# A change to a kernel

A Trainium2 kernel in Tile. Each change is traced through the code before it is run; then its result is given, and at the end why.

## The inputs

From the reference program:

~~~python
D_MODEL = 1024
BATCH = 1
SEQ = 512
DEPTH = 2
GRID_W = 64
CTX_LEN = 256
N_MOD = 9
D_FF = 2816
EPS = 1e-6
S5_WIDTH = D_MODEL // 2
S5_GROUP = 16
S5_GROUPS = S5_WIDTH // S5_GROUP
S5_STATE = 64
POOL_WINDOWS = (2, 4, 8, 16)
POOL_WIDTH = D_MODEL - S5_WIDTH
POOL_GROUP = POOL_WIDTH // len(POOL_WINDOWS)
EVEN_MIX_WIDTH = S5_WIDTH + POOL_WIDTH
GDN_HEADS = 8
GDN_HEAD_DIM = D_MODEL // GDN_HEADS
GDN_WIDTH = GDN_HEADS * GDN_HEAD_DIM
GDN_CONV = 7
GDN_CHUNK = 64
GDN_IN_WIDTH = 4 * GDN_WIDTH + 4 * GDN_HEADS
N_EVEN = (DEPTH + 1) // 2
N_ODD = DEPTH // 2
kernel_name = 'hybrid_s5_pool_gdn_diffusion_block'
~~~

The reference program's inputs, by name, type and shape:

~~~text
x: float32 [1, 512, 1024]
c: float32 [1, 1024]
ctx: float32 [1, 256, 1024]
c_ctx: float32 [1024]
w_mod: float32 [2, 1024, 9216]
b_mod: float32 [2, 9216]
norm_g: float32 [2, 3, 1024]
ffn1_w13: float32 [2, 1024, 5632]
ffn1_w2: float32 [2, 2816, 1024]
ffn2_w13: float32 [2, 1024, 5632]
ffn2_w2: float32 [2, 2816, 1024]
ev_w_in: float32 [1, 1024, 1024]
s5_lambda_re: float32 [1, 2, 32, 64]
s5_lambda_im: float32 [1, 2, 32, 64]
s5_log_step: float32 [1, 2, 32]
s5_b_re: float32 [1, 32, 64, 16]
s5_b_im: float32 [1, 32, 64, 16]
s5_c_re: float32 [1, 32, 16, 64]
s5_c_im: float32 [1, 32, 16, 64]
s5_d: float32 [1, 512]
s5_w_glu: float32 [1, 512, 512]
s5_b_glu: float32 [1, 512]
pool_w: float32 [1, 4, 128, 128]
pool_scale: float32 [1, 512]
ev_w_out: float32 [1, 1024, 1024]
gdn_w_in: float32 [1, 1024, 4128]
gdn_conv_w: float32 [1, 7, 3072]
gdn_a_log: float32 [1, 2, 8]
gdn_dt_bias: float32 [1, 2, 8]
gdn_norm_g: float32 [1, 128]
gdn_w_out: float32 [1, 1024, 1024]
final_norm_g: float32 [1024]
~~~

## The kernel

This version passes the check below. Parts that the changes do not touch are left out, as marked.

~~~python
from contextlib import ExitStack
import numpy as np
import concourse.bass as bass
import concourse.tile as tile
from concourse import mybir
from concourse._compat import with_exitstack
F32 = mybir.dt.float32
F32R = mybir.dt.float32r
BF16 = mybir.dt.bfloat16
I32 = mybir.dt.int32
AF = mybir.ActivationFunctionType
ALU = mybir.AluOpType
PSUM = bass.MemoryType.PSUM
P = 128
D = 1024
KD = 8
NX = 512
NC = 256
NT = NX + NC
# ... lines 20 to 30 left out
V_EYE = V_S5D + 4
V_GNG = V_EYE + 16
V_CONV = V_GNG + 1
V_END = V_CONV + 168
NB = 96
NBX = 64
ORDER_F = list(range(NBX, NB)) + list(range(NBX))
ORDER_B = list(range(NB - 1, NBX - 1, -1)) + list(range(NBX - 1, -1, -1))
# ... lines 39 to 45 left out
class Kern:
    def __init__(self, ctx, tc, A):
        self.ctx, self.tc, self.A = ctx, tc, A
# ... lines 49 to 51 left out
        self.const = ctx.enter_context(tc.tile_pool(name="const", bufs=1))
# ... lines 53 to 55 left out
    def dump(self, name, t):
        if name in self.A:
            self.nc.sync.dma_start(self.A[name], t)
# ... lines 59 to 67 left out
    def sps(self):
        return self.dps(1)
# ... lines 70 to 72 left out
        self.order = order
# ... lines 74 to 112 left out
    def split(self, hi, lo, src):
        self.nc.scalar.activation(hi, src, AF.Copy)
        self.nc.vector.tensor_sub(lo, src, hi.bitcast(F32))
    def rsqrt(self, pool, s, shape):
        nc = self.nc
        r = pool.tile(shape, F32, name="rsq_r", tag="rsq_r" + str(shape), bufs=2)
        a = pool.tile(shape, F32, name="rsq_a", tag="rsq_a" + str(shape), bufs=2)
        nc.vector.tensor_scalar(r.bitcast(I32), s.bitcast(I32), 1, None, op0=ALU.logical_shift_right)
        nc.vector.tensor_scalar(r.bitcast(I32), r.bitcast(I32), -1.0, float(0x5F3759DF), op0=ALU.mult, op1=ALU.add)
        for _ in range(3):
            nc.vector.scalar_tensor_tensor(a, r, -0.5, r, op0=ALU.mult, op1=ALU.mult)
            nc.vector.tensor_mul(a, a, s)
            nc.vector.scalar_tensor_tensor(r, a, 1.5, r, op0=ALU.add, op1=ALU.mult)
        return r
    def setup(self):
        nc, c, A = self.nc, self.const, self.A
        self.vecs = c.tile([P, V_END], F32, name="vecs")
        nc.scalar.dma_start(self.vecs, A["vecs"])
        self.ident = c.tile([P, P], F32, name="ident")
        nc.scalar.dma_start(self.ident, A["ident"])
        self.ones = c.tile([P, P], F32, name="ones")
        nc.vector.memset(self.ones, 1.0)
        self.xs = ExitStack()
        self.xT = self.xs.enter_context(self.tc.tile_pool(name="xT", bufs=1, side="right")).tile([P, KD, NT], F32, name="xT")
        self.modv = [c.tile([P, 72, 2], F32, name=f"modv{l}") for l in range(2)]
        self.normA = c.tile([P, 2, 3, 2, KD], F32, name="normA")
# ... lines 139 to 145 stand in the diff
        nc, A = self.nc, self.A
        nc.scalar.dma_start(self.xT[:, :, XS], A["x"])
        nc.scalar.dma_start(self.xT[:, :, CS], A["ctx"])
    def mod_item(self, mp, cbc, layer, j, streams=(0, 1)):
        nc = self.nc
        w = mp.tile([P, D], F32, name=f"wm{layer}_{j}", tag="wm", bufs=2)
        nc.gpsimd.dma_start(w, self.A["wmod"][layer, j])
        for s in streams:
            scr = mp.tile([P, D], BF16, name="mscr", tag="mscr", bufs=1)
            nc.vector.scalar_tensor_tensor(scr, w, 1.0, cbc[:, s], op0=ALU.mult, op1=ALU.mult,
                                           accum_out=self.modv[layer][:, j, s:s + 1])
    def mod_finish(self, layer, k, streams=(0, 1)):
        nc = self.nc
        n, r = divmod(k, 3)
        for s in streams:
            m = self.modv[layer][:, 8 * k:8 * k + 8, s]
            nc.vector.tensor_add(m, m, self.vecs[:, V_BMOD + layer * 72 + 8 * k:V_BMOD + layer * 72 + 8 * k + 8])
            if r == 1:
                g = self.vecs[:, V_NG + (layer * 3 + n) * 8:V_NG + (layer * 3 + n) * 8 + 8]
# ... lines 165 to 167 left out
    def mod_gen(self, layer, ks, streams=lambda k: (0, 1)):
        nc, A = self.nc, self.A
        with self.tc.tile_pool(name=f"mod{layer}{ks[0]}", bufs=1, side="right") as mp:
# ... lines 171 to 196 left out
        q = self.work.tile([P, 512], F32, name="sq", tag="sq")
        nc.scalar.activation(q[:, :n], self.xT[:, d, s], AF.Square)
        nc.vector.tensor_add(self.sqsum[:, s], self.sqsum[:, s], q[:, :n])
    def norm_r(self, s):
# ... lines 201 to 203 left out
        st = self.psum()
# ... lines 205 to 216 left out
    def norm_apply(self, rb, d, s, layer, n, h=None):
# ... lines 218 to 220 left out
        t = self.work.tile([P, 512], F32, name="nt", tag="nt")
        nc.vector.tensor_mul(t[:, :w], self.xT[:, d, s], rb[:, :w])
        u = t
        nc.scalar.activation(u[:, :w], t[:, :w], AF.Identity, bias=self.modv[layer][:, 24 * n + d, si:si + 1],
                             scale=self.normA[:, layer, n, si, d:d + 1])
# ... lines 226 to 318 left out
    def s5_const(self):
        nc, A, tc = self.nc, self.A, self.tc
# ... lines 321 to 325 left out
        V = nc.vector
        with tc.tile_pool(name="s5a", bufs=1, side="right") as sp:
# ... lines 328 to 374 left out
            sn, cs = t32(), t32()
# ... lines 376 to 401 left out
            sq = [lbc]
# ... lines 403 to 431 left out
            for kind in range(2):
# ... lines 433 to 437 left out
                if kind == 0:
# ... lines 439 to 441 left out
                    zo, f0, f1 = z5(zz[0]), wide(f[:, 0]), wide(f[:, 1])
# ... lines 443 to 454 left out
                for e in range(ne):
                    cur = zz[e % 2]
                    for d in range(2):
                        slot = e if d == 0 else ne - 1 - e
# ... lines 459 to 463 left out
        with tc.tile_pool(name="s5b", bufs=1, side="right") as sp:
            for k in range(4):
# ... lines 466 to 472 left out
                for d in range(2):
                    for h in range(2):
                        rs = slice(64 * h, 64 * h + 64)
# ... lines 476 to 507 left out
    def proj_tile(self, src, j):
        w = self.slab(src, j)
        px, pc = self.psum(), self.psum()
# ... lines 511 to 532 left out
    def mixer0(self):
        nc, A, tc = self.nc, self.A, self.tc
        V = nc.vector
# ... lines 536 to 546 left out
        def proj(j):
            px, pc = self.proj_tile("evin", j)
# ... lines 549 to 570 left out
        def S(m):
# ... lines 572 to 609 left out
        lx = late.enter_context(tc.tile_pool(name="m0x", bufs=1))
        X = lx.tile([P, 2, NB, 2, 16], F32, name="X")
# ... lines 612 to 615 left out
        def rec():
            f0, b0 = ORDER_F[0], ORDER_B[0]
# ... lines 618 to 626 left out
        R = rec()
# ... lines 628 to 630 left out
        with tc.tile_pool(name="m0p", bufs=1) as bp:
            yb = (bp.tile([P, 4, NT], F32R, name="ybh"), bp.tile([P, 4, NT], F32R, name="ybl"))
            PN, Q = {}, {}
# ... lines 634 to 646 left out
            def pool_b(j):
# ... lines 648 to 653 left out
                pc = self.psum()
# ... lines 655 to 661 left out
            def pool_c(j):
                px, pc = self.psum(), self.psum()
# ... lines 664 to 686 left out
        with tc.tile_pool(name="m0o", bufs=1) as op:
# ... lines 688 to 690 left out
            G = {}
            def Y(m):
# ... lines 693 to 699 left out
                gt = op.tile([NB, 8, 8, 16], F32, name=f"G{m}", tag="G", bufs=1)
                for h in range(2):
                    py = self.psum()
                    for i in range(4):
# ... lines 704 to 707 left out
                        rs = slice(64 * g2, 64 * g2 + 64)
# ... lines 709 to 729 left out
            for j in range(2):
                w = self.slab("glu", j)
                for i in range(2):
                    m = 2 * j + i
                    px, pc = self.psum(), self.psum()
                    for s, acc in ((XS, px), (CS, pc[:, :NC])):
                        for k in range(4):
                            self.mm3(acc, w, 4 * i + k, gs, (slice(None), k, s), k == 0, k == 3)
                    sg = op.tile([P, NT], F32, name=f"sg{m}", tag="sg", bufs=1)
                    b = self.vecs[:, V_BGLU + m:V_BGLU + m + 1]
                    nc.scalar.activation(sg[:, XS], px, AF.Sigmoid, bias=b)
                    nc.scalar.activation(sg[:, CS], pc[:, :NC], AF.Sigmoid, bias=b)
                    V.tensor_mul(sg, sg, gT[:, m])
                    self.split(ya[0][:, m], ya[1][:, m], sg)
# ... lines 744 to 748 left out
    def mixer1(self):
        nc, A, tc = self.nc, self.A, self.tc
        V = nc.vector
        es = ExitStack()
        cp = es.enter_context(tc.tile_pool(name="g1c", bufs=1, side="right"))
        hpes = ExitStack()
# ... lines 755 to 770 stand in the diff
            for s, acc in ((XS, px),) + (((CS, pc[:, :NC]),) if with_ctx else ()):
                for k in range(KD):
                    self.mm3(acc, w, k, self.h, (slice(None), k, s), k == 0, k == KD - 1)
                    if k % 2 == 1 or s.start == 0:
                        yield None
# ... lines 776 to 784 stand in the diff
            z = cp.tile([P, 2, 8, 6], F32, name="gz")
            b = cp.tile([P, 2, 8, 6], F32, name="gb")
            pt = self.sps()
            for c in range(6):
                nc.tensor.transpose(pt[:, c * 32:(c + 1) * 32], ab[:, c * P:(c + 1) * P], self.ident[:32, :32])
            pv = pt[:, :192].rearrange("p (c k n) -> p k n c", c=6, k=2)
# ... lines 791 to 808 stand in the diff
            nc.scalar.activation(al, row[:, 1], AF.Exp)
            V.scalar_tensor_tensor(gat.rearrange("p d h c -> p (d h) c"), u.rearrange("p d h c -> p (d h) c"), -1.0,
                                   al[:, :, None].to_broadcast([P, 16, 6]), op0=ALU.mult, op1=ALU.mult)
            pt = self.sps()
            for d in range(2):
                g = gat[:, d].rearrange("p h c -> p (h c)")
                nc.tensor.matmul(pt[:, d * 48:d * 48 + 48], tri[:, d], g, start=True, stop=True)
                nc.tensor.matmul(pt[:, 96 + d * 48:96 + d * 48 + 48], tri[:, 3 - d], g, start=True, stop=True)
                nc.tensor.matmul(pt[:, 192 + d * 48:192 + d * 48 + 48], self.ones, g, start=True, stop=True)
# ... lines 818 to 850 stand in the diff
                    nc.tensor.transpose(pt[:, c * P:(c + 1) * P], kT[:, (c0 + c) * P:(c0 + c + 1) * P], self.ident)
# ... lines 852 to 1009 stand in the diff
                        V.scalar_tensor_tensor(O[:, c], po[:, :P], R["sG"][:, d, c:c + 1], O[:, c],
                                               op0=ALU.mult, op1=ALU.add)
                    V.scalar_tensor_tensor(O[:, c], pa[:, :P], R["sg"][:, c:c + 1], O[:, c], op0=ALU.mult, op1=ALU.add)
# ... lines 1013 to 1021 stand in the diff
            V.tensor_mul(O, O, r[:, :, None].to_broadcast([P, 4, P]))
            yield
# ... lines 1024 to 1062 stand in the diff
                if o is None:
                    step()
                else:
                    out = o
# ... lines 1067 to 1096 stand in the diff
        self.xT = self.xs.enter_context(tc.tile_pool(name="xT1", bufs=1)).tile([P, KD, NX], F32, name="xT1")
        nc.sync.dma_start(self.xT, self.xspill)
# ... lines 1099 to 1105 stand in the diff
                for k in range(8):
                    self.mm3(acc, w, k, oT, (slice(None), k, slice(None)), k == 0, k == 7)
                V.scalar_tensor_tensor(self.xT[:, j, XS], acc, self.gate[:, 1, 1, 0, j:j + 1], self.xT[:, j, XS],
                                       op0=ALU.mult, op1=ALU.add)
                self.sq_add(j, XS)
                self.slab_done()
        es.close()
    def final_norm(self):
        nc = self.nc
        rb = self.norm_r(XS)
        for d in range(KD):
            t = self.work.tile([P, 512], F32, name="nt", tag="nt")
            u = t
            nc.vector.tensor_mul(t, self.xT[:, d, XS], rb)
            nc.scalar.activation(u, t, AF.Identity, scale=self.vecs[:, V_FG + d:V_FG + d + 1])
            nc.sync.dma_start(self.A["out"][d], u)
# ... lines 1122 to 1127 left out
        self.xs.close()
        self.ps.close()
    def body(self, until):
        tc = self.tc
        self.psum_pools(8)
        self.setup()
        self.load_x()
# ... lines 1135 to 1141 stand in the diff
        for s in (XS, CS):
            for d in range(KD):
                self.sq_add(d, s)
        self.start_stream(order)
        self.new_h()
        self.norm(XS, 0, 0)
        self.norm(CS, 0, 0)
# ... lines 1149 to 1156 left out
        if until == 1:
            self.nc.sync.dma_start(self.A["dbg"], self.xT)
# ... lines 1159 to 1212 left out
def pack(inputs):
# ... lines 1214 to 1243 left out
    out["s5p"] = np.stack([gp(I["s5_lambda_re"][0]), gp(I["s5_lambda_im"][0]),
                           gp(np.broadcast_to(I["s5_log_step"][0][:, :, None], (2, 32, 64)))], axis=1)
    out["s5b"] = np.stack([v[0].reshape(16, 2, 64, 16).transpose(1, 2, 0, 3).reshape(P, 256)
                           for v in (I["s5_b_re"], I["s5_b_im"])], axis=1)
    out["s5c"] = np.stack([v[0].reshape(16, 2, 16, 64).transpose(1, 3, 0, 2).reshape(P, 256)
                           for v in (I["s5_c_re"], I["s5_c_im"])], axis=1)
    w = I["ev_w_in"][0].reshape(KD, P, 8, P)
    out["evin"] = w.transpose(2, 1, 0, 3).reshape(8, P, 1024)
    out["glu"] = I["s5_w_glu"][0].reshape(4, P, 2, 2, P).transpose(2, 1, 3, 0, 4).reshape(2, P, 1024)
    out["poolw"] = I["pool_w"][0].transpose(1, 0, 2).reshape(1, P, 512)
    w = I["ev_w_out"][0].reshape(2, 4, P, 4, 2, P)
    out["evouta"] = w[0].transpose(2, 1, 3, 0, 4).reshape(4, P, 1024)
    out["evoutb"] = w[1].transpose(2, 1, 3, 0, 4).reshape(4, P, 1024)
    out["band"] = band()
    w = I["gdn_w_in"][0]
    w = np.concatenate([w[:, :2048], w[:, 2080:], w[:, 2048:2176]], axis=1)
    out["gin"] = w.reshape(KD, P, 33, P).transpose(2, 1, 0, 3).reshape(33, P, 1024)
    out["gout"] = I["gdn_w_out"][0].reshape(8, P, 8, P).transpose(2, 1, 0, 3).reshape(8, P, 1024)
    out["gdnrow"] = np.stack([I["gdn_dt_bias"][0].reshape(16), I["gdn_a_log"][0].reshape(16)])
    t = np.arange(P)
# ... lines 1264 to 1276 stand in the diff
    Kern(ctx, tc, args).run()
def kernel(**inputs):
    import concourse.bacc as _bacc
    from concourse.bass_utils import run_bass_kernel_spmd as _run
    nc = _bacc.Bacc("TRN2", target_bir_lowering=False, num_devices=1)
    arrays, args = {}, {}
    for name, a in pack(inputs).items():
        arrays[f"in_{name}_dram"] = a
        args[name] = nc.dram_tensor(f"in_{name}_dram", a.shape, mybir.dt.from_np(a.dtype), kind="ExternalInput").ap()
    args["out"] = nc.dram_tensor("out_0_dram", (KD, P, NX), F32, kind="ExternalOutput").ap()
# ... lines 1287 to 1290 left out
    return np.ascontiguousarray(o.reshape(D, NX).T[None])
~~~

## The check

Each version is built for the chip and then run in the instruction-level simulator with its race detector on. The run must end, and the outputs must be finite and agree with the reference within bounds. A version can fail by a data race, a semaphore race, a deadlock, NaN or inf, wrong values, a read of memory that it has not written, or a refusal by the build. The simulator fills memory that was never written with NaN and refuses most reads of bytes that still belong to an earlier tile. Tile gives a tile its slot at its first write; tiles of one tag take their slots in the order in which the code first writes them, while other ready work may be reordered; a deadlock over slots is found when the kernel is built.

## Change 1, to the kernel above

~~~diff
--- before.py
+++ after.py
@@ -139,7 +139,7 @@
         self.gate = c.tile([P, 2, 3, 2, KD], F32, name="gate")
         self.s5l8 = c.tile([P, 2, 2, 2, 16], F32, name="s5l8")
         self.dram = self.ctx.enter_context(self.tc.tile_pool(name="dram", bufs=1, space=bass.MemoryType.DRAM))
-        self.sqsum = c.tile([P, NT], F32, name="sqsum")
+        self.sqsum = c.tile([P, 776], F32, name="sqsum")
         self.work = self.ctx.enter_context(self.tc.tile_pool(name="work", bufs=2))
         self.small = self.ctx.enter_context(self.tc.tile_pool(name="small", bufs=1))
     def load_x(self):
@@ -755,16 +755,17 @@
         hpool = None
         tri = cp.tile([P, 4, P], F32, name="tri")
         nc.gpsimd.dma_start(tri, A["tri"])
-        lev = cp.tile([P, 7, 2, P], BF16, name="lev")
         row = cp.tile([P, 2, 16], F32, name="gdnrow")
         nc.gpsimd.dma_start(row, bass.AP(tensor=A["gdnrow"].tensor, offset=A["gdnrow"].offset, ap=[[0, P], [16, 2], [1, 16]]))
-        og = cp.tile([P, 8, NX], F32, name="og")
+        unit_x = cp.tile([P, 32, 16], F32, name="unitx")
+        nc.gpsimd.dma_start(unit_x.rearrange("p r m -> p (r m)"), A["unitx"])
+        ogd = self.dram.tile([2, 8, P, NX], F32, name="ogd")
         gat = cp.tile([P, 2, 8, 6], F32, name="gat")
         bet = cp.tile([P, 2, 8, 6], F32, name="bet")
         neG = cp.tile([P, 2, 8, 6], F32, name="neG")
         eR = cp.tile([P, 2, 8, 6], F32, name="eR")
         eT = cp.tile([P, 2, 8, 6], F32, name="eT")
-        def dense(j, with_ctx, ab=False):
+        def dense(j, with_ctx):
             w = self.slab("gin", j)
             px = self.dps()
             pc = self.dps() if with_ctx else None
@@ -776,9 +777,6 @@
             self.slab_done()
             yield (px, pc)
         def gates(px, pc, cp):
-            lf = cp.tile([P, 7, 2, P], F32, name="levf")
-            nc.gpsimd.dma_start(lf, A["lev"])
-            V.tensor_copy(lev, lf)
             ab = cp.tile([32, NT], F32, name="abT")
             nc.scalar.activation(ab[:, XS], px[:32], AF.Copy)
             nc.scalar.activation(ab[:, CS], pc[:32, :NC], AF.Copy)
@@ -791,18 +789,17 @@
             V.tensor_add(z.rearrange("p d h c -> p (d h) c"), pv[:, 0], row[:, 0][:, :, None].to_broadcast([P, 16, 6]))
             V.tensor_copy(b.rearrange("p d h c -> p (d h) c"), pv[:, 1])
             nc.scalar.activation(bet, b, AF.Sigmoid)
-            e, u, d = (cp.tile([P, 2, 8, 6], F32, name=f"gt{i}") for i in range(3))
+            e, u, d, one = (cp.tile([P, 2, 8, 6], F32, name=f"gt{i}") for i in range(4))
             V.scalar_tensor_tensor(d, z, -1.0, z, op0=ALU.mult, op1=ALU.min)
             nc.scalar.activation(e, d, AF.Exp)
             V.tensor_scalar(u, e, 1.0, None, op0=ALU.add)
             V.tensor_scalar(d, u, -1.0, None, op0=ALU.add)
             nc.scalar.activation(u, u, AF.Ln)
-            zero = cp.tile([P, 2, 8, 6], F32, name="gt3")
-            V.tensor_scalar(zero, d, 0.0, None, op0=ALU.is_equal)
-            V.tensor_add(d, d, zero)
+            V.tensor_scalar(one, d, 0.0, None, op0=ALU.is_equal)
+            V.tensor_add(d, d, one)
             V.reciprocal(d, d)
             V.tensor_mul(u, u, d)
-            V.tensor_add(u, u, zero)
+            V.tensor_add(u, u, one)
             V.tensor_mul(u, u, e)
             V.scalar_tensor_tensor(u, z, 0.0, u, op0=ALU.max, op1=ALU.add)
             al = cp.tile([P, 16], F32, name="gal")
@@ -818,33 +815,42 @@
             for i, t in enumerate((neG, eR, eT)):
                 nc.scalar.activation(t.rearrange("p d h c -> p (d h c)"), pt[:, i * 96:(i + 1) * 96], AF.Exp)
             V.tensor_scalar(neG, neG, -1.0, None, op0=ALU.mult)
-        def ht(name, shape, dt=F32, bufs=None):
-            return hpool.tile(shape, dt, name=name, tag=name, **({"bufs": bufs} if bufs else {}))
+        def ht(name, shape, bufs=1, dt=F32):
+            return hpool.tile(shape, dt, name=name, tag=name, bufs=bufs)
         def pad_in(px, pc):
-            t = ht("pad", [P, 777])
+            t = ht("pad", [P, 777], 2)
             for z0, n in ((0, 3), (515, 3), (774, 3)):
-                V.memset(t[:, z0:z0 + n], 0.0)
+                nc.gpsimd.memset(t[:, z0:z0 + n], 0.0)
             nc.scalar.activation(t[:, 3:515], px, AF.Copy)
             if pc is not None:
                 nc.scalar.activation(t[:, 518:774], pc[:, :NC], AF.Copy)
             return t
         def conv(t, tile, out, n):
-            y = ht("cv", [P, 771], bufs=1)
+            y = self.sqsum
             w = V_CONV + tile * 7
             V.tensor_scalar(y[:, :n], t[:, 0:n], self.vecs[:, w:w + 1], None, op0=ALU.mult)
             for i in range(1, 7):
+                yield
                 V.scalar_tensor_tensor(y[:, :n], t[:, i:i + n], self.vecs[:, w + i:w + i + 1], y[:, :n],
                                        op0=ALU.mult, op1=ALU.add)
-                if i % 2 == 0:
-                    yield
             nc.scalar.activation(out[:, :NX], y[:, :NX], AF.Silu)
             if n > NX:
                 nc.scalar.activation(out[:, NX:], y[:, 515:771], AF.Silu)
             yield
         SEQ = ([4, 5, 0, 1, 2, 3], [5, 4, 3, 2, 1, 0])
-        def common(hd, kT, vT, qT, R):
-            kn, nv = ht("kn", [P, 6, P]), ht("nv", [P, 6, P])
-            sq = ht("sqs", [P, 10])
+        def fixed():
+            F = {}
+            F["X"] = [hpool.tile([P, 6, P], F32, name=f"fX{d}", bufs=1) for d in range(2)]
+            F["P"] = [hpool.tile([P, 2, 6, 32], F32, name=f"fP{d}", bufs=1) for d in range(2)]
+            F["Q"] = [hpool.tile([P, 6, 64], F32, name=f"fQ{d}", bufs=1) for d in range(2)]
+            F["L"] = hpool.tile([P, 16, 32], F32, name="fL", bufs=1)
+            for v in F.values():
+                for t in (v if isinstance(v, list) else [v]):
+                    nc.gpsimd.memset(t, 0.0)
+            return F
+        def pre(hd, kT, qT, R):
+            sq = ht("sqs", [P, 10], 2)
+            kn = ht("kn", [P, 6, P], 2)
             for c0, n in ((0, 4), (4, 2)):
                 pt = self.sps()
                 for c in range(n):
@@ -852,158 +858,245 @@
                 nc.scalar.activation(kn[:, c0:c0 + n], pt[:, :n * P].rearrange("p (c d) -> p c d", c=n), AF.Copy)
                 yield
             for c in range(6):
-                nc.scalar.activation(ht("junk", [P, P], BF16), kn[:, c], AF.Square, accum_out=sq[:, c:c + 1])
+                nc.scalar.activation(ht("junk", [P, P], 2, BF16), kn[:, c], AF.Square, accum_out=sq[:, c:c + 1])
             pt = self.sps()
             for c in range(4):
                 nc.tensor.transpose(pt[:, c * P:(c + 1) * P], qT[:, c * P:(c + 1) * P], self.ident)
             for c in range(4):
-                nc.scalar.activation(ht("junk", [P, P], BF16), pt[:, c * P:(c + 1) * P], AF.Square,
+                nc.scalar.activation(ht("junk", [P, P], 2, BF16), pt[:, c * P:(c + 1) * P], AF.Square,
                                      accum_out=sq[:, 6 + c:7 + c])
             yield
             V.tensor_scalar(sq, sq, EPS, None, op0=ALU.add)
             rs = self.rsqrt(self.small, sq, [P, 10])
-            ir = ht("ir", [P, 6])
+            ir = ht("ir", [P, 6], 2)
             V.tensor_mul(ir, sq[:, :6], rs[:, :6])
-            r2 = ht("r2", [P, 6])
+            r2 = ht("r2", [P, 6], 2)
             V.tensor_mul(r2, rs[:, :6], rs[:, :6])
-            s = ht("s", [P, 2, 6])
+            s = ht("s", [P, 2, 6], 2)
             V.tensor_mul(s, bet[:, :, hd], r2[:, None, :].to_broadcast([P, 2, 6]))
-            sR = ht("sR", [P, 2, 6])
+            yield
+            sR = ht("sR", [P, 2, 6], 2)
             V.tensor_mul(sR, s, eR[:, :, hd])
-            sg = ht("sg", [P, 4])
+            sg = ht("sg", [P, 4], 2)
             V.tensor_scalar(sg, rs[:, 6:10], float(P) ** -0.5, None, op0=ALU.mult)
-            sG = ht("sG", [P, 2, 4])
+            sG = ht("sG", [P, 2, 4], 2)
             V.scalar_tensor_tensor(sG, neG[:, :, hd, 0:4], -1.0, sg[:, None, :].to_broadcast([P, 2, 4]),
                                    op0=ALU.mult, op1=ALU.mult)
-            yield
+            R.update(kT=kT, qT=qT, kn=kn, ir=ir, sR=sR, sg=sg, sG=sG)
+            yield
+            E, N, Q = [], [], []
+            for d in range(2):
+                e = ht(f"E{d}", [P, 6, P])
+                E.append(e)
+                for c0, n in ((0, 4), (4, 2)):
+                    gt = self.work.tile([P, 512], F32, name="gt", tag="sq").rearrange("p (c i) -> p c i", i=P)
+                    V.tensor_mul(gt[:, :n], tri[:, d][:, None, :].to_broadcast([P, n, P]),
+                                 gat[:, d, hd, c0:c0 + n][:, :, None].to_broadcast([P, n, P]))
+                    pt = self.sps()
+                    nc.tensor.matmul(pt[:, :n * P], tri[:, 3 - d], gt[:, :n].rearrange("p c i -> p (c i)"),
+                                     start=True, stop=True)
+                    nc.scalar.activation(e[:, c0:c0 + n], pt[:, :n * P].rearrange("p (c i) -> p c i", c=n), AF.Exp)
+                    yield
+                N.append(ht(f"NT{d}", [P, 6, P], 2))
+                Q.append(ht(f"aq{d}", [P, 4, P], 2))
+            for c0, n in ((0, 4), (4, 2)):
+                pt = self.sps()
+                for c in range(n):
+                    cs = slice((c0 + c) * P, (c0 + c + 1) * P)
+                    nc.tensor.matmul(pt[:, c * P:(c + 1) * P], kT[:, cs], kT[:, cs], start=True, stop=True)
+                for c in range(n):
+                    for d in range(2):
+                        V.scalar_tensor_tensor(N[d][:, c0 + c], pt[:, c * P:(c + 1) * P], s[:, d, c0 + c:c0 + c + 1],
+                                               E[d][:, c0 + c], op0=ALU.mult, op1=ALU.mult)
+                    if c % 2 == 1:
+                        yield
+            R.update(N=N, aq=Q)
+            R["leaf"] = True
+            for d in range(2):
+                V.tensor_mul(E[d][:, 0:4], E[d][:, 0:4], tri[:, d][:, None, :].to_broadcast([P, 4, P]))
+            yield
+            pt = self.sps()
+            for c in range(4):
+                cs = slice(c * P, (c + 1) * P)
+                nc.tensor.matmul(pt[:, cs], kT[:, cs], qT[:, cs], start=True, stop=True)
+            for c in range(4):
+                for d in range(2):
+                    V.scalar_tensor_tensor(Q[d][:, c], pt[:, c * P:(c + 1) * P], s[:, d, c:c + 1], E[d][:, c],
+                                           op0=ALU.mult, op1=ALU.mult)
+                if c % 2 == 1:
+                    yield
+        def sub(t, b):
+            return t[32 * b:32 * b + 32, :, 32 * b:32 * b + 32]
+        def solve(hd, R):
+            N = R["N"]
+            L = FX["L"]
+            lt = ht("lt", [P, 6, 32])
+            for b in range(4):
+                nc.scalar.activation(L[32 * b:32 * b + 32, 0:6], sub(N[0], b), AF.Copy)
+                nc.scalar.activation(lt[32 * b:32 * b + 32], sub(N[1], b), AF.Copy)
+            yield
+            V.transpose(L[:, 6:12].rearrange("p n f -> p (n f)"), lt.rearrange("p n f -> p (n f)"))
+            lm = ht("lm", [P, 32, 32])
+            l0 = L[:, 0, 0:1]
+            V.transpose(lm.rearrange("p f s -> p (f s)"),
+                        bass.AP(tensor=l0.tensor, offset=l0.offset, ap=[list(l0.ap[0]), [1, 32], [32, 16], [0, 2]]))
+            xm = self.work.tile([P, 512], F32, name="xm", tag="nt").rearrange("p (r m) -> p r m", m=16)
+            nc.scalar.activation(xm, unit_x, AF.Copy)
+            yield
+            for j in range(31):
+                n, m = 31 - j, (j + 2) // 2
+                t = self.work.tile([P, 512], F32, name="lw", tag="sq")
+                t = t[:, :n * m].rearrange("p (r m) -> p r m", m=m)
+                V.tensor_mul(t, lm[:, j + 1:, j][:, :, None].to_broadcast([P, n, m]),
+                             xm[:, j, :m][:, None, :].to_broadcast([P, n, m]))
+                yield
+                V.tensor_sub(xm[:, j + 1:, :m], xm[:, j + 1:, :m], t)
+                yield
+            xc = self.work.tile([P, 512], F32, name="xc", tag="nt").rearrange("p (m s) -> p m s", s=32)
+            V.transpose(xc.rearrange("p m s -> p (m s)"), xm.rearrange("p r m -> p m r"))
+            xp, xq = ht("xp", [P, 12, 32]), ht("xq", [P, 12, 32])
+            V.tensor_copy(xp.rearrange("p n (m s) -> p n m s", s=2), xc.rearrange("p m (n s) -> p n m s", s=2)[:, :12])
+            yield
+            V.transpose(xq.rearrange("p n f -> p (n f)"), xp.rearrange("p n f -> p (n f)"))
+            yield
+            X = FX["X"]
+            for d in range(2):
+                x, xt = ((xp, xq) if d == 0 else (xq, xp))
+                ns = slice(6 * d, 6 * d + 6)
+                for b in range(4):
+                    rs = slice(32 * b, 32 * b + 32)
+                    V.tensor_copy(sub(N[d], b), xt[rs, ns])
+                    if b != (3 if d == 0 else 0):
+                        nc.scalar.activation(sub(X[d], b), x[rs, ns], AF.Copy)
+                f, sx = ((0, 32), (96, 64))[d]
+                nc.gpsimd.memset(X[d][sx:sx + 32, :, f:f + 32], 0.0)
+                for r0, c0, n in ((0, 32, 32), (64, 96, 32), (0, 64, 64)):
+                    if d == 0:
+                        r0, c0 = c0, r0
+                    nc.gpsimd.memset(N[d][r0:r0 + n, :, c0:c0 + n], 0.0)
+            yield
+            FS = (((0, 1), (2, 3)), ((1, 0), (3, 2)))
+            for d in range(2):
+                Pz = FX["P"][d]
+                pp = self.sps()
+                for i, (f, s) in enumerate(FS[d]):
+                    for c in range(6):
+                        nc.tensor.matmul(pp[32 * s:32 * s + 32, c * 32:(c + 1) * 32], N[d][:, c, 32 * s:32 * s + 32],
+                                         X[d][:, c, 32 * f:32 * f + 32], start=True, stop=True,
+                                         tile_position=(0, 32 * s))
+                for i, (f, s) in enumerate(FS[d]):
+                    rs = slice(32 * s, 32 * s + 32)
+                    o, p_ = Pz[rs, i], pp[rs, :192].rearrange("p (c i) -> p c i", c=6)
+                    if i:
+                        V.tensor_copy(o, p_)
+                    else:
+                        nc.scalar.activation(o, p_, AF.Copy)
+                yield
+            for d in range(2):
+                Pz = FX["P"][d]
+                pq, px = self.sps(), self.sps()
+                i0 = d
+                f0, s0 = FS[d][i0]
+                for i, (f, s) in enumerate(FS[d]):
+                    for c in range(6):
+                        nc.tensor.matmul(pq[32 * f:32 * f + 32, c * 32:(c + 1) * 32], Pz[:, i, c],
+                                         N[d][:, c, 32 * s:32 * s + 32], start=True, stop=True,
+                                         tile_position=(0, 32 * f))
+                for c in range(6):
+                    nc.tensor.matmul(px[32 * s0:32 * s0 + 32, c * 32:(c + 1) * 32], N[d][:, c, 32 * s0:32 * s0 + 32],
+                                     Pz[:, i0, c], start=True, stop=True, tile_position=(0, 32 * s0))
+                for i, (f, s) in enumerate(FS[d]):
+                    rs = slice(32 * f, 32 * f + 32)
+                    o, p_ = N[d][rs, :, 32 * s:32 * s + 32], pq[rs, :192].rearrange("p (c i) -> p c i", c=6)
+                    if i:
+                        V.tensor_scalar(o, p_, -1.0, None, op0=ALU.mult)
+                    else:
+                        nc.scalar.activation(o, p_, AF.Copy, scale=-1.0)
+                nc.scalar.activation(X[d][32 * s0:32 * s0 + 32, :, 32 * f0:32 * f0 + 32],
+                                     px[32 * s0:32 * s0 + 32, :192].rearrange("p (c i) -> p c i", c=6), AF.Copy, scale=-1.0)
+                yield
+            for d in range(2):
+                f, s = (0, 64) if d == 0 else (64, 0)
+                pp = self.sps()
+                for c in range(6):
+                    nc.tensor.matmul(pp[s:s + 64, c * 64:(c + 1) * 64], N[d][:, c, s:s + 64], X[d][:, c, f:f + 64],
+                                     start=True, stop=True, tile_position=(0, s))
+                nc.scalar.activation(FX["Q"][d][s:s + 64], pp[s:s + 64, :384].rearrange("p (c i) -> p c i", c=6), AF.Copy)
+            yield
+            for d in range(2):
+                f, s = (0, 64) if d == 0 else (64, 0)
+                pq = self.sps()
+                for c in range(6):
+                    nc.tensor.matmul(pq[f:f + 64, c * 64:(c + 1) * 64], FX["Q"][d][:, c], N[d][:, c, s:s + 64],
+                                     start=True, stop=True, tile_position=(0, f))
+                V.tensor_scalar(N[d][f:f + 64, :, s:s + 64], pq[f:f + 64, :384].rearrange("p (c i) -> p c i", c=6),
+                                -1.0, None, op0=ALU.mult)
+            yield
+            if hd == 0:
+                self.dump("TT0", N[0])
+                self.dump("TT1", N[1])
+        def values(vT, R):
+            nv = ht("nv", [P, 6, P], 2)
             for c0, n in ((0, 4), (4, 2)):
                 pt = self.sps()
                 for c in range(n):
                     nc.tensor.transpose(pt[:, c * P:(c + 1) * P], vT[:, (c0 + c) * P:(c0 + c + 1) * P], self.ident)
                 for c in range(n):
                     nc.scalar.activation(nv[:, c0 + c], pt[:, c * P:(c + 1) * P], AF.Copy,
-                                         scale=ir[:, c0 + c:c0 + c + 1])
-                yield
-            if hd == 0:
-                for n_, t_ in (("kT", kT), ("vT", vT), ("qT", qT), ("kn", kn), ("nv", nv), ("s_", s), ("sR", sR), ("sg", sg), ("sG", sG)):
-                    self.dump(n_, t_)
-            R.update(kT=kT, qT=qT, kn=kn, nv=nv, s=s, sR=sR, sg=sg, sG=sG)
-        def unit(hd, d, R, O, done, slot):
-            kT, qT, s = R["kT"], R["qT"], R["s"]
-            def ut(name, bufs=1):
-                return hpool.tile([P, P], F32, name=name, tag=f"u_{name}{slot}", bufs=bufs)
-            while len(locks) == 2:
-                yield
-            lk = (set(range(2)) - set(locks)).pop()
-            locks.append(lk)
-            E = ht(f"E{lk}", [P, 6, P], bufs=1)
-            for c0, n in ((0, 4), (4, 2)):
-                gt = ht("gt", [P, 4, P], bufs=1)
-                V.tensor_mul(gt[:, :n], tri[:, d][:, None, :].to_broadcast([P, n, P]),
-                             gat[:, d, hd, c0:c0 + n][:, :, None].to_broadcast([P, n, P]))
-                pt = self.sps()
-                nc.tensor.matmul(pt[:, :n * P], tri[:, 3 - d], gt[:, :n].rearrange("p c i -> p (c i)"),
-                                 start=True, stop=True)
-                nc.scalar.activation(E[:, c0:c0 + n], pt[:, :n * P].rearrange("p (c i) -> p c i", c=n), AF.Exp)
-                yield
-            NT_ = ht(f"NT{slot}", [P, 6, P], bufs=1)
-            for c0, n in ((0, 4), (4, 2)):
-                pt = self.sps()
-                for c in range(n):
-                    cs = slice((c0 + c) * P, (c0 + c + 1) * P)
-                    nc.tensor.matmul(pt[:, c * P:(c + 1) * P], kT[:, cs], kT[:, cs], start=True, stop=True)
-                for c in range(n):
-                    V.scalar_tensor_tensor(NT_[:, c0 + c], pt[:, c * P:(c + 1) * P], s[:, d, c0 + c:c0 + c + 1],
-                                           E[:, c0 + c], op0=ALU.mult, op1=ALU.mult)
-                yield
-            aq = ht(f"aq{slot}", [P, 4, P], bufs=1)
-            V.tensor_mul(E[:, 0:4], E[:, 0:4], tri[:, d][:, None, :].to_broadcast([P, 4, P]))
-            pt = self.sps()
-            for c in range(4):
-                cs = slice(c * P, (c + 1) * P)
-                nc.tensor.matmul(pt[:, cs], kT[:, cs], qT[:, cs], start=True, stop=True)
-            for c in range(4):
-                V.scalar_tensor_tensor(aq[:, c], pt[:, c * P:(c + 1) * P], s[:, d, c:c + 1], E[:, c],
-                                       op0=ALU.mult, op1=ALU.mult)
-            yield
-            for c0, n in ((4, 2), (0, 4)):
-                N = NT_[:, c0:c0 + n]
-                def blk(t):
-                    return t.rearrange("p (c i) -> p c i", i=P)[:, :n]
-                def mask(l):
-                    y = self.work.tile([P, 512], F32, name="invy", tag="sq" if lk else "nt")
-                    y = y.rearrange("p (c i) -> p c i", i=P)[:, :n]
-                    V.tensor_mul(y, N, lev[:, l, d][:, None, :].to_broadcast([P, n, P]))
-                    return y
-                y = mask(0)
-                XT = ht(f"XT{lk}", [P, 4, P], bufs=1)[:, :n]
-                V.tensor_sub(XT, self.ident[:, None, :].to_broadcast([P, n, P]), y)
-                y = mask(1)
-                yield
-                pt = self.sps()
-                for i in range(n):
-                    nc.tensor.transpose(pt[:, i * P:(i + 1) * P], XT[:, i], self.ident)
-                X = ht(f"X{lk}", [P, 4, P], bufs=1)[:, :n]
-                nc.scalar.activation(X, blk(pt), AF.Copy)
-                yield
-                for l in range(1, 7):
-                    pp = self.sps()
-                    for i in range(n):
-                        nc.tensor.matmul(pp[:, i * P:(i + 1) * P], y[:, i], X[:, i], start=True, stop=True)
-                    Pm = ht(f"Pm{lk}", [P, 4, P], bufs=1)[:, :n]
-                    nc.scalar.activation(Pm, blk(pp), AF.Copy)
-                    if l < 6:
-                        y = mask(l + 1)
+                                         scale=R["ir"][:, c0 + c:c0 + c + 1])
+                yield
+            R["nv"] = nv
+        def scan(hd, R, O):
+            kT, qT = R["kT"], R["qT"]
+            S = [None, None]
+            done = set()
+            def ut(name, d, bufs=1):
+                return ht(f"u_{name}{d}", [P, P], bufs)
+            for n in range(6):
+                r, v, kt = {}, {}, {}
+                last = n == 5
+                for d in range(2):
+                    c = SEQ[d][n]
+                    if S[d] is None:
+                        r[d] = R["nv"][:, c]
+                    else:
+                        pa = self.sps()
+                        nc.tensor.matmul(pa[:, :P], kT[:, c * P:(c + 1) * P], S[d], start=True, stop=True)
+                        r[d] = ut("r", d)
+                        V.scalar_tensor_tensor(r[d], pa[:, :P], neG[:, d, hd, c:c + 1], R["nv"][:, c],
+                                               op0=ALU.mult, op1=ALU.add)
+                    if not last:
+                        kt[d] = ut("kt", d)
+                        nc.scalar.activation(kt[d], R["kn"][:, c], AF.Copy, scale=R["sR"][:, d, c:c + 1])
+                if n:
                     yield
-                    pq = self.sps()
-                    for i in range(n):
-                        nc.tensor.matmul(pq[:, i * P:(i + 1) * P], Pm[:, i], XT[:, i], start=True, stop=True)
-                    if l < 6:
-                        px = self.sps()
-                        for i in range(n):
-                            nc.tensor.matmul(px[:, i * P:(i + 1) * P], XT[:, i], Pm[:, i], start=True, stop=True)
-                        V.tensor_sub(XT, XT, blk(pq))
-                        V.tensor_sub(X, X, blk(px))
+                for d in range(2):
+                    c = SEQ[d][n]
+                    pv = self.sps()
+                    nc.tensor.matmul(pv[:, :P], R["N"][d][:, c], r[d], start=True, stop=True)
+                    v[d] = ut("v", d)
+                    nc.scalar.activation(v[d], pv[:, :P], AF.Copy)
+                yield
+                Sold = list(S)
+                for d in range(2):
+                    c = SEQ[d][n]
+                    if last:
+                        break
+                    pu = self.sps()
+                    nc.tensor.matmul(pu[:, :P], kt[d], v[d], start=True, stop=True)
+                    S[d] = ut("S", d, 2)
+                    if Sold[d] is None:
+                        nc.scalar.activation(S[d], pu[:, :P], AF.Copy)
                     else:
-                        V.tensor_sub(N, XT, blk(pq))
-                    yield
-            locks.remove(lk)
-            if hd == 0:
-                self.dump(f"TT{d}", NT_)
-                self.dump(f"aq{d}", aq)
-            S = None
-            for n, c in enumerate(SEQ[d]):
-                last = n == 5
-                cs = slice(c * P, (c + 1) * P)
-                if S is None:
-                    r = R["nv"][:, c]
-                else:
-                    r = ut("r")
-                    pa = self.sps()
-                    nc.tensor.matmul(pa[:, :P], kT[:, cs], S, start=True, stop=True)
-                    V.scalar_tensor_tensor(r, pa[:, :P], neG[:, d, hd, c:c + 1], R["nv"][:, c], op0=ALU.mult, op1=ALU.add)
-                    yield
-                pv = self.sps()
-                nc.tensor.matmul(pv[:, :P], NT_[:, c], r, start=True, stop=True)
-                v = ut("v")
-                nc.scalar.activation(v, pv[:, :P], AF.Copy)
-                if not last:
-                    kt = ut("kt")
-                    V.tensor_scalar(kt, R["kn"][:, c], R["sR"][:, d, c:c + 1], None, op0=ALU.mult)
-                yield
-                Sold = S
-                if not last:
-                    pu = self.sps()
-                    nc.tensor.matmul(pu[:, :P], kt, v, start=True, stop=True)
-                    S = ut("S", 2)
-                    if Sold is None:
-                        nc.scalar.activation(S, pu[:, :P], AF.Copy)
-                    else:
-                        V.scalar_tensor_tensor(S, Sold, eT[:, d, hd, c:c + 1], pu[:, :P], op0=ALU.mult, op1=ALU.add)
-                if c < 4:
+                        V.scalar_tensor_tensor(S[d], Sold[d], eT[:, d, hd, c:c + 1], pu[:, :P],
+                                               op0=ALU.mult, op1=ALU.add)
+                for d in range(2):
+                    c = SEQ[d][n]
+                    if c >= 4:
+                        continue
                     po, pa = self.sps(), self.sps()
-                    nc.tensor.matmul(po[:, :P], qT[:, cs], Sold, start=True, stop=True)
-                    nc.tensor.matmul(pa[:, :P], aq[:, c], v, start=True, stop=True)
+                    nc.tensor.matmul(po[:, :P], qT[:, c * P:(c + 1) * P], Sold[d], start=True, stop=True)
+                    nc.tensor.matmul(pa[:, :P], R["aq"][d][:, c], v[d], start=True, stop=True)
                     if c not in done:
                         nc.scalar.activation(O[:, c], po[:, :P], AF.Copy, scale=R["sG"][:, d, c:c + 1])
                     else:
@@ -1013,9 +1106,9 @@
                     done.add(c)
                 yield
         def finish(hd, O):
-            sq = ht("so", [P, 4])
+            sq = ht("so", [P, 4], 2)
             for c in range(4):
-                nc.scalar.activation(ht("junk", [P, P], BF16), O[:, c], AF.Square, accum_out=sq[:, c:c + 1])
+                nc.scalar.activation(ht("junk", [P, P], 2, BF16), O[:, c], AF.Square, accum_out=sq[:, c:c + 1])
             yield
             V.tensor_scalar(sq, sq, 1.0 / P, EPS, op0=ALU.mult, op1=ALU.add)
             r = self.rsqrt(self.small, sq, [P, 4])
@@ -1024,39 +1117,55 @@
             pt = self.sps()
             for c in range(4):
                 nc.tensor.transpose(pt[:, c * P:(c + 1) * P], O[:, c], self.ident)
-            nc.scalar.activation(og[:, hd], pt, AF.Copy, scale=self.vecs[:, V_GNG:V_GNG + 1])
-            yield
-        live = []
-        heads = {}
-        locks = []
-        convs = []
-        def kind(k):
-            return [g for g in live if g[0] == k]
+            on = ht("on", [P, NX], 2)
+            nc.scalar.activation(on, pt, AF.Copy, scale=self.vecs[:, V_GNG:V_GNG + 1])
+            nc.sync.dma_start(ogd[0, hd], on)
+            yield
+        STAGES = ("conv", "pre", "solve", "scan", "finish")
+        heads = []
+        live = {}
+        def stage_gen(st, hd):
+            H = heads[hd]
+            if st == "conv":
+                for i in range(3):
+                    while len(H["pads"]) <= i:
+                        yield
+                    yield from conv(*H["pads"][i])
+                    H["in"] = i + 1
+            elif st == "pre":
+                yield from pre(hd, H["kT"], H["qT"], H)
+                yield from values(H["vT"], H)
+            elif st == "solve":
+                yield from solve(hd, H)
+            elif st == "scan":
+                H["O"] = ht("O", [P, 4, P], 2)
+                yield from scan(hd, H, H["O"])
+            else:
+                yield from finish(hd, H["O"])
         def step():
-            if convs and not kind("conv"):
-                live.append(convs.pop(0))
-            for item in list(live):
-                if next(item[1], "end") == "end":
-                    live.remove(item)
-            for hd, st in heads.items():
-                if st["state"] == "conv" and not [g for g in kind("conv") + convs if g[2] == hd] and len(st["in"]) == 3:
-                    if not kind("common") and (hd < 2 or (heads[hd - 2]["state"] == "finish" and
-                                                          not [g for g in kind("finish") if g[2] == hd - 2])):
-                        st["state"] = "common"
-                        st["R"] = {}
-                        live.append(("common", common(hd, *st["in"], st["R"]), hd))
-                elif st["state"] == "common" and "s" in st["R"] and not [g for g in kind("common") if g[2] == hd]:
-                    st["state"], st["todo"], st["done"] = "units", [0, 1], set()
-                    st["O"] = ht("O", [P, 4, P])
-                elif st["state"] == "units":
-                    while st["todo"] and len(kind("unit")) < 3 and \
-                            not any(heads[o].get("todo") for o in heads if o < hd):
-                        d = st["todo"].pop(0)
-                        slot = (set(range(3)) - {g[3] for g in kind("unit")}).pop()
-                        live.append(("unit", unit(hd, d, st["R"], st["O"], st["done"], slot), hd, slot))
-                    if not st["todo"] and not [g for g in kind("unit") if g[2] == hd]:
-                        st["state"] = "finish"
-                        live.append(("finish", finish(hd, st["O"]), hd))
+            for st in reversed(STAGES):
+                if st in live:
+                    hd, g = live[st]
+                    if next(g, "end") == "end":
+                        heads[hd]["done"].add(st)
+                        del live[st]
+                if st not in live:
+                    nxt = next((h for h in range(len(heads)) if st not in heads[h]["done"]), None)
+                    if nxt is None:
+                        continue
+                    H = heads[nxt]
+                    if st == "conv":
+                        ok = True
+                    elif st == "solve":
+                        ok = "leaf" in H
+                    elif st == "scan":
+                        ok = "solve" in H["done"] and "pre" in H["done"]
+                    else:
+                        ok = STAGES[STAGES.index(st) - 1] in H["done"]
+                    if st == "pre" and nxt >= 2 and "scan" not in heads[nxt - 2]["done"]:
+                        ok = False
+                    if ok:
+                        live[st] = (nxt, stage_gen(st, nxt))
         def run_dense(j, with_ctx):
             out = None
             for o in dense(j, with_ctx):
@@ -1067,30 +1176,31 @@
             return out
         with tc.tile_pool(name="g1g", bufs=1, side="right") as gp:
             gates(*run_dense(32, True), gp)
-        for n_, t_ in (("gat", gat), ("bet", bet), ("neG", neG), ("eR", eR), ("eT", eT)):
-            self.dump(n_, t_)
         hpool = hpes.enter_context(tc.tile_pool(name="g1h", bufs=2, side="right"))
+        FX = fixed()
         for hd in range(8):
-            while hd >= 3 and heads[hd - 3]["state"] != "finish":
+            while hd >= 3 and "scan" not in heads[hd - 3]["done"]:
                 step()
-            heads[hd] = st = {"state": "conv", "in": []}
-            for base, nm, w in ((0, "kT", NT), (8, "vT", NT), (16, "qT", NX)):
+            H = {"done": set(), "pads": [], "in": 0}
+            heads.append(H)
+            for n, (base, nm, w) in enumerate(((0, "kT", NT), (16, "qT", NX), (8, "vT", NT))):
                 px, pc = run_dense(base + hd, base < 16)
-                if nm == "vT":
-                    while hd > 0 and heads[hd - 1]["state"] in ("conv", "common"):
-                        step()
-                while len(convs) + len(kind("conv")) >= 2:
+                while n >= 2 and H["in"] < n - 1 or hd and heads[hd - 1]["in"] < min(3, n + 2):
                     step()
-                out = ht(nm, [P, w], bufs=1 if nm == "vT" else 3)
-                convs.append(("conv", conv(pad_in(px, pc), base + hd, out, 771 if base < 16 else 512), hd))
-                st["in"].append(out)
+                while nm == "vT" and hd and "pre" not in heads[hd - 1]["done"]:
+                    step()
+                H[nm] = ht(nm, [P, w], 1 if nm == "vT" else 3)
+                H["pads"].append((pad_in(px, pc), base + hd, H[nm], 771 if base < 16 else 512))
         for hd in range(8):
             px, _ = run_dense(24 + hd, False)
-            while heads[hd]["state"] != "finish" or [g for g in kind("finish") if g[2] == hd]:
+            while "finish" not in heads[hd]["done"]:
                 step()
-            z = ht("cv", [P, 771], bufs=1)[:, :NX]
+            z = self.work.tile([P, 512], F32, name="z", tag="sq")
             nc.scalar.activation(z, px, AF.Silu)
-            V.tensor_mul(og[:, hd], og[:, hd], z)
+            on = ht("on", [P, NX], 2)
+            nc.sync.dma_start(on, ogd[0, hd])
+            V.tensor_mul(on, on, z)
+            nc.sync.dma_start(ogd[1, hd], on)
         hpes.close()
         self.hs.close()
         self.xs = ExitStack()
@@ -1099,7 +1209,9 @@
         with tc.tile_pool(name="oT", bufs=1) as op:
             oT = (op.tile([P, 8, NX], F32R, name="oTh"), op.tile([P, 8, NX], F32R, name="oTl"))
             for hd in range(8):
-                self.split(oT[0][:, hd], oT[1][:, hd], og[:, hd])
+                og = op.tile([P, NX], F32, name=f"og{hd}", tag="og", bufs=4)
+                nc.sync.dma_start(og, ogd[1, hd])
+                self.split(oT[0][:, hd], oT[1][:, hd], og)
             for j in range(8):
                 w = self.slab("gout", j)
                 acc = self.dps()
@@ -1135,7 +1247,7 @@
         f = lambda n: [(n, j) for j in range(66)]
         order = f("ffn01") + [("evin", j) for j in range(8)] + [("poolw", 0)] + [("evoutb", j) for j in range(4)]
         order += [("glu", j) for j in range(2)] + [("evouta", j) for j in range(4)]
-        order += f("ffn02") + f("ffn11") + [("gin", 32)] + [("gin", b + i) for i in range(8) for b in (0, 8, 16)]
+        order += f("ffn02") + f("ffn11") + [("gin", 32)] + [("gin", b + i) for i in range(8) for b in (0, 16, 8)]
         order += [("gin", 24 + i) for i in range(8)] + [("gout", i) for i in range(8)] + f("ffn12")
         for _ in self.mod_gen(0, (1, 0)):
             pass
@@ -1264,13 +1376,8 @@
     le = (t[:, None] <= t[None, :]).astype(np.float32)
     lt = (t[:, None] < t[None, :]).astype(np.float32)
     out["tri"] = np.stack([le, le.T, lt, lt.T], axis=1)
-    lev = np.zeros((P, 7, 2, P), np.float32)
-    for l in range(7):
-        a, b = t[:, None], t[None, :]
-        m = (a >> (l + 1) == b >> (l + 1)) & (a >> l != b >> l) & (a < b)
-        lev[:, l, 0] = m
-        lev[:, l, 1] = m.T
-    out["lev"] = lev
+    slot, r, m = np.arange(P)[:, None, None], np.arange(32)[None, :, None], np.arange(16)[None, None, :]
+    out["unitx"] = (r == 2 * m + slot % 2).astype(np.float32).reshape(P, 512)
     return {k: np.ascontiguousarray(v, dtype=np.float32) for k, v in out.items()}
 @with_exitstack
 def kernel_body(ctx: ExitStack, tc: tile.TileContext, args):
~~~

### Trace

1. Diff hunks in order.
   - `sqsum` grows from NT=768 to 776 columns.
   - `lev` and the resident `og` (16 KiB) go. `unit_x` [P,32,16] and the DRAM tile `ogd` [2,8,P,NX] come.
   - `gates` drops the `lf` load and renames `zero` to `one`.
   - `ht` has new defaults. `pad_in` clears with gpsimd. `conv` accumulates in `self.sqsum`.
   - `fixed()` makes zeroed `FX` tiles: X, P, Q, L.
   - `common` and `unit` become `pre`, `solve`, `values`, `scan`.
   - `finish` stores to `ogd`. `step` becomes a five-stage pipeline with one generator per stage.
   - The head loop runs in the order k, q, v; `order` and `pack` follow.

2. `sqsum` as scratch. `conv` writes `y[:, :n]` with n up to 771, inside 776, and only one conv generator is live. Question: does conv data leak into the norm after `gout`? There `self.sq_add(j, XS)` executes `tensor_add(self.sqsum[:, s], self.sqsum[:, s], q)`. The head of `sq_add` is left out. `setup` and `load_x`, printed whole around `sqsum`, show no clear, and `body` calls `sq_add` from d=0 soon after them. An initialisation at d=0 inside the hidden head fits, and would overwrite leftovers, but it is not visible. No printed line shows a fault; this stays a residual risk.

3. Pads (tag `pad`, 2 slots). The guard is `n >= 2 and H["in"] < n - 1 or hd and heads[hd - 1]["in"] < min(3, n + 2)`.
   - Head 0: n=0 and n=1 fill both slots; n=2 waits for `in` ≥ 1, freeing the first.
   - Head 1: n=0 waits for head 0 `in` ≥ 2, so only its third pad can live; n=1 waits for 3; n=2 needs its own 1.
   - Head 7 is the same as head 1.
   For q, `t[:, 518:774]` is unwritten. The taps read at most column 6+511=517, which the memset (515,3) covers. k and v read to 776, cleared by (774,3). Every byte read has a writer.

4. Stage buffers.
   - kT and qT have 3 slots: head 3 waits for `"scan"` of head 0.
   - vT has 1 slot: the loop waits for `"pre"` of the previous head, and `pre` includes `values`, the last reader.
   - kn, nv, NT, aq, sR, sG have 2 slots: `nxt >= 2 and "scan" not in heads[nxt - 2]["done"]` blocks `pre`.
   - E has 1 slot and is used only inside `pre`, which is serial.
   - O has 2: finish(hd-2) has about three yields and ends long before scan(hd).
   Each wait in the Python loops names a stage whose inputs are already issued: conv of head hd-1 has all three pads before head hd starts. No cycle appears.

5. Tag `sq` in `work` (2 slots) carries `lw`, `gt` and `z`. `lw` lives over one yield: product, yield, `tensor_sub`. In between, `pre` may write `gt` and its matmul reads it in the same step; then `z` may come. Could `z` need the slot of the live `lw`? Slots come from a free pool, and the `gt` slot is free after its matmul, so `z` takes that one. Tag `nt` holds only `xm` and `xc` in this phase, two tiles for two slots.

6. Leaf solve, data. L slots 0..5 get `sub(N[0], b)`; 6..11 get transposed blocks of N[1]; 12..15 stay zero from the gpsimd memset. The hand-built pattern reads [1,32],[32,16],[0,2]: 1024 elements per partition, last element 15·32+31=511, inside the 512 of a row. Its dim 0 alone steps partitions, which the Trainium skill's SBUF page requires. VectorE transposes 32×32 blocks only, as the Trainium skill's VectorE page says, and that is what the code wants: `lm[slot, f, row]`, slot=2n+rep.

7. Leaf solve, loop. j=0: n=31, m=1; rows 1..31 lose lm[·,f,0]·xm[0]. j=15: n=16, m=8, 128 columns of `t`. j=30: n=1, m=16. For rep=1 and even j the extra column 2m+1=j+1 has xm[j]=0. The unit tile `r == 2*m + slot%2` matches. The result is X=((I+N)^-1)^T for d=0 in `xp`, and `xq` is its transpose. For d=1 L is already transposed, so roles swap, as `(xp, xq) if d == 0 else (xq, xp)` does. The unmasked half of N is never used, since only rows f>j are read.

8. Merges. `FS` for d=0 pairs (0,1),(2,3). `pp` gives N_fs^T·A_f^T on partitions of s. K is all 128 partitions, so foreign rows must be zero: X has only diagonal blocks plus X[0][32:64,0:32], cleared again each head by `memset(X[d][sx:sx + 32...` before use. d=1 clears X[1][64:96,96:128]; its i0=1 pair (3,2) rewrites exactly that. `Pz[rs, i]` uses fixed rows, the rest zeroed by `fixed()`. `pq` gives A_f·N_fs·A_s on partitions of f, negated into N[f,s]. The 64 level repeats it, with (0,64) and (64,0); Q rows outside s stay zero. The wrong triangle of N is cleared at (0,32),(64,96),(0,64), mirrored for d=0. Algebra agrees with the removed `V.tensor_sub(N, XT, ...)` result.

9. Banks. Outputs start at 32s or 64, matching `tile_position`; `first_mm` clears only the written quadrants, by the Trainium skill's PSUM page. Widths 192 and 384 fit 512. ACT and VectorE read one `pp` in different quadrants, and Tile serialises same-bank pairs. Only written partitions are read.

10. Scan. n=0: c=4 and c=5, no O. n=2: c=0 and 3, first writes. n=4: c=2 and 1, accumulating. n=5 ends at 3 and 0. `u_S` has 2 slots: new S and Sold, whose `po` read follows in the same step. r, kt and v are read within their trip.

11. Gate path. `ogd[0, hd]` is written in `finish`, read after `"finish"` is done, and rewritten as `ogd[1, hd]`; Tile orders the DRAM tile's accesses. `on` is consumed where it is written.

12. Space and slabs. The `g1h` pool grows by roughly 11 KiB, while `og` and `lev` release 19.5 KiB against 2 KiB for `unit_x`, so the peak falls. The later `og` tag costs 8 KiB after 16 were freed. `order` lists (0, 16, 8) as the loop does.

13. Weighing. No certain fault is found. The riskiest new access is `sqsum` reused as conv scratch, resting on the hidden start of `sq_add`; next is the hand-built transpose pattern, closed by its 512-element bound and the memset of `fL`. The forecast is a pass.

Verdict before the run: it passes the check (chance of passing: 75 in 100).

### Result

The version passed the check.

## Why change 1 passed

A near version was refused by the build:

~~~text
ValueError: Not enough space for pool "g1h" with 112.0625 kb per partition, max_allocated=0 in MemoryType.SB. There was 89.25 kb per partition left
  Pool allocated at kernel.py:1172
  line 1383, in kernel: kernel_body(tc, args)
~~~

From that version to this one (the hunks that bear on the fault; 3 others are left out):

~~~diff
--- before.py
+++ after.py
@@ -760,5 +760,5 @@
         unit_x = cp.tile([P, 32, 16], F32, name="unitx")
         nc.gpsimd.dma_start(unit_x.rearrange("p r m -> p (r m)"), A["unitx"])
-        og = cp.tile([P, 8, NX], F32, name="og")
+        ogd = self.dram.tile([2, 8, P, NX], F32, name="ogd")
         gat = cp.tile([P, 2, 8, 6], F32, name="gat")
         bet = cp.tile([P, 2, 8, 6], F32, name="bet")
@@ -841,8 +841,8 @@
         def fixed():
             F = {}
-            F["X"] = [hpool.tile([P, 6, P], F32, name=f"fX{d}") for d in range(2)]
-            F["P"] = [hpool.tile([P, 2, 6, 32], F32, name=f"fP{d}") for d in range(2)]
-            F["Q"] = [hpool.tile([P, 6, 64], F32, name=f"fQ{d}") for d in range(2)]
-            F["L"] = hpool.tile([P, 16, 32], F32, name="fL")
+            F["X"] = [hpool.tile([P, 6, P], F32, name=f"fX{d}", bufs=1) for d in range(2)]
+            F["P"] = [hpool.tile([P, 2, 6, 32], F32, name=f"fP{d}", bufs=1) for d in range(2)]
+            F["Q"] = [hpool.tile([P, 6, 64], F32, name=f"fQ{d}", bufs=1) for d in range(2)]
+            F["L"] = hpool.tile([P, 16, 32], F32, name="fL", bufs=1)
             for v in F.values():
                 for t in (v if isinstance(v, list) else [v]):
@@ -946,5 +946,5 @@
             for j in range(31):
                 n, m = 31 - j, (j + 2) // 2
-                t = ht("lw", [P, 256], 2)
+                t = self.work.tile([P, 512], F32, name="lw", tag="sq")
                 t = t[:, :n * m].rearrange("p (r m) -> p r m", m=m)
                 V.tensor_mul(t, lm[:, j + 1:, j][:, :, None].to_broadcast([P, n, m]),
@@ -953,5 +953,5 @@
                 V.tensor_sub(xm[:, j + 1:, :m], xm[:, j + 1:, :m], t)
                 yield
-            xc = ht("xc", [P, 16, 32])
+            xc = self.work.tile([P, 512], F32, name="xc", tag="nt").rearrange("p (m s) -> p m s", s=32)
             V.transpose(xc.rearrange("p m s -> p (m s)"), xm.rearrange("p r m -> p m r"))
             xp, xq = ht("xp", [P, 12, 32]), ht("xq", [P, 12, 32])
@@ -1113,5 +1118,7 @@
             for c in range(4):
                 nc.tensor.transpose(pt[:, c * P:(c + 1) * P], O[:, c], self.ident)
-            nc.scalar.activation(og[:, hd], pt, AF.Copy, scale=self.vecs[:, V_GNG:V_GNG + 1])
+            on = ht("on", [P, NX], 2)
+            nc.scalar.activation(on, pt, AF.Copy, scale=self.vecs[:, V_GNG:V_GNG + 1])
+            nc.sync.dma_start(ogd[0, hd], on)
             yield
         STAGES = ("conv", "pre", "solve", "scan", "finish")
@@ -1191,5 +1198,8 @@
             z = self.work.tile([P, 512], F32, name="z", tag="sq")
             nc.scalar.activation(z, px, AF.Silu)
-            V.tensor_mul(og[:, hd], og[:, hd], z)
+            on = ht("on", [P, NX], 2)
+            nc.sync.dma_start(on, ogd[0, hd])
+            V.tensor_mul(on, on, z)
+            nc.sync.dma_start(ogd[1, hd], on)
         hpes.close()
         self.hs.close()
~~~

The easiest break was SBUF space in `g1h`, a pool opened with `bufs=2`. Every `ht` tag now states its own count (default 1), but the tiles in `fixed()` are made by `hpool.tile` directly and would inherit 2; `bufs=1` there keeps them single.

With each tile rounded up to 32 bytes per partition, the near version's tags add to 114,752 bytes, exactly the message's 112.0625 kb, against 89.25 kb left. This version's pool adds to 100,416 bytes, 98.0625 KiB. Doubling X, P, Q and L had cost 14,336 bytes. `lw` and `xc` cost 4,096 more, now in `work` under the existing tags `sq` and `nt`, and the new `on` costs 4,096.

The other half is `og = cp.tile([P, 8, NX], F32, name="og")`, 16 KiB resident beside the pool. Moving it to `ogd` in DRAM leaves 89.25 + 16 = 105.25 KiB, so 98.0625 fits with 7.1875 to spare. By this count neither half suffices alone: single `fixed()` tiles with `og` kept need at least 94.0625 of 89.25, and doubled tiles with `ogd` need 112.0625 of 105.25 (both not run).

The deciding rule, that a pool's summed slots must fit what earlier pools left, comes from the message.

On a chip. No chip run of this version is shown, and a pass in the simulator leaves that open.

The trace in hindsight. The forecast was right. Step 12 decided it for space. Recounted, `g1h` goes from 88,928 to 100,416 bytes, 11.22 KiB, which bears out "roughly 11 KiB"; 19.5 KiB is released against 2 KiB for `unit_x`. The net fall from a kernel that fits is a sound close. It did not name `bufs=1` in `fixed()`, the line that holds the sum down.



Step 2 rested on the left-out head of `sq_add`; the pass shows in the simulator that conv leftovers in `sqsum` do not spoil the later norm. Step 5 relied on slots coming from a free pool; no slot deadlock was found in the build.

To carry over. When tiles are created directly in a pool whose default is `bufs=2`, beside a helper that defaults to 1, check each for its own count, then sum the pool in bytes together with the resident tiles that the same change adds or drops.
